# A change to a kernel

A Trainium2 kernel in raw Bass. Each change is traced through the code before it is run; then its result is given, and at the end why.

## The inputs

From the reference program:

~~~python
D_MODEL = 1024
BATCH = 1
SEQ = 2048
DEPTH = 1
D_MIX = D_MODEL
D_HYENA = D_MIX // 2
D_POOL = D_MIX - D_HYENA
HYENA_ORDER = 2
SHORT_CONV = 3
FILTER_EMB = 33
FILTER_HIDDEN = 64
FILTER_INNER = 2
DECAY_TARGET = 1e-2
FAST_DECAY_PCT = 0.3
SLOW_DECAY_PCT = 1.5
POOL_WINDOWS = (2, 4, 8, 16)
N_POOL_GROUPS = len(POOL_WINDOWS)
POOL_GROUP = D_POOL // N_POOL_GROUPS
D_HY_STREAMS = (HYENA_ORDER + 1) * D_HYENA
D_IN_PROJ = D_HY_STREAMS + D_HYENA + 2 * D_POOL
DEEPNORM_ALPHA = (2.0 * DEPTH) ** 0.25
DEEPNORM_BETA = (8.0 * DEPTH) ** -0.25
LN_EPS = 1e-5
kernel_name = "hybrid_hyena_pool_adaln_deepnorm_encoder"
_drawn_inputs = setup_inputs
def setup_inputs(seed: int = 0) -> dict:
    key = jax.random.key(seed)
    ks = jax.random.split(key, 21)
    f32 = jnp.float32
    def nrm(k, shape, scale):
        return jax.random.normal(k, shape, f32) * scale
    n = DEPTH
    return {
        "x": nrm(ks[0], (BATCH, SEQ, D_MODEL), 1.0),
        "c": nrm(ks[1], (BATCH, D_MODEL), 1.0),
        "w_ada": nrm(ks[2], (n, D_MODEL, 3 * D_MODEL), 0.5 * D_MODEL ** -0.5),
        "b_ada": nrm(ks[3], (n, 3 * D_MODEL), 0.02),
        "w_in": nrm(ks[4], (n, D_MODEL, D_IN_PROJ), D_MODEL ** -0.5),
        "b_in": nrm(ks[5], (n, D_IN_PROJ), 0.02),
        "conv_w": nrm(ks[6], (n, SHORT_CONV, D_HY_STREAMS), SHORT_CONV ** -0.5),
        "conv_b": nrm(ks[7], (n, D_HY_STREAMS), 0.02),
        "filt_w1": nrm(ks[8], (n, FILTER_EMB, FILTER_HIDDEN), FILTER_EMB ** -0.5),
        "filt_b1": nrm(ks[9], (n, FILTER_HIDDEN), 0.1),
        "filt_w_inner": nrm(ks[10], (n, FILTER_INNER, FILTER_HIDDEN, FILTER_HIDDEN), FILTER_HIDDEN ** -0.5),
        "filt_b_inner": nrm(ks[11], (n, FILTER_INNER, FILTER_HIDDEN), 0.1),
        "filt_w_out": nrm(ks[12], (n, FILTER_HIDDEN, HYENA_ORDER * 2 * D_HYENA),
                          FILTER_HIDDEN ** -0.5 * (SEQ / 8.0) ** -0.5),
        "filt_freq": 1.0 + nrm(ks[13], (n, FILTER_HIDDEN), 0.1),
        "hyena_bias": nrm(ks[14], (n, HYENA_ORDER, D_HYENA), 1.0),
        "pool_w": nrm(ks[15], (n, N_POOL_GROUPS, POOL_GROUP, POOL_GROUP), POOL_GROUP ** -0.5),
        "pool_scale": 1.0 + nrm(ks[16], (n, D_POOL), 0.1),
        "w_out": nrm(ks[17], (n, D_MIX, D_MODEL), D_MIX ** -0.5 * DEEPNORM_BETA),
        "b_out": nrm(ks[18], (n, D_MODEL), 0.02),
        "ln_g": 1.0 + nrm(ks[19], (n, D_MODEL), 0.05),
        "ln_b": nrm(ks[20], (n, D_MODEL), 0.02),
    }
def setup_inputs(seed=0):
    import zlib
    import numpy as np
    out = dict(_drawn_inputs(seed))
    spreads = {}
    factors = {'b_in': 3.832, 'pool_scale': 8.0, 'b_out': 8.0, 'ln_b': 2.95}
    for name, (base, spread) in spreads.items():
        noise = np.random.default_rng([zlib.crc32(name.encode()), seed]).standard_normal(out[name].shape)
        drawn = base * np.exp(spread * noise) if base else spread * noise
        out[name] = jnp.asarray(drawn.astype(out[name].dtype))
    for name, factor in factors.items():
        out[name] = (out[name] * factor).astype(out[name].dtype)
    return out
~~~

## The kernel

This version passes the check below. Parts that the changes do not touch are left out, as marked.

~~~python
from contextlib import ExitStack
import math
import numpy as np
import concourse.bass as bass
from concourse import mybir
F32 = mybir.dt.float32
F32R = mybir.dt.float32r
ALU = mybir.AluOpType
ACT = mybir.ActivationFunctionType
P = 128
D = 1024
L = 2048
DH = 512
NF = 2 * L
KT = D // P
PROJ = 3 * DH + DH + 2 * DH
EMB, HID = 33, 64
# ... lines 18 to 20 left out
CH = 512
# ... lines 22 to 29 left out
def _hilo(a, axis):
    hi = _round12(a)
    lo = _round12(np.asarray(a, np.float64) - hi)
    return np.ascontiguousarray(np.stack([hi, lo], axis=axis))
def shape_tables():
    tau = 2 * np.pi
    def row(slot, t1, t2):
        q = slot // 2
        ang = tau * ((q * (64 * t1 + t2)) % NF) / NF
        v = np.where(slot % 2 == 0, np.cos(ang), -np.sin(ang))
        return np.where(slot == 0, 1.0, np.where(slot == 1, 1.0 - 2.0 * (t1 % 2), v))
    p = np.arange(P)
    t1, j = p % 32, p // 32
    slot, jo = p // 2, p % 2
    g = np.arange(GS)[:, None, None]
    same = (j[:, None] % 2) == jo[None, :]
    parts = [row(slot[None, None, :], t1[None, :, None] + 32 * h, 16 * j[None, :, None] + g) * same for h in range(2)]
    w1s = _hilo(parts[0], 2)
    apart = np.array([0, 3, 1, 2])
    ahead, behind = (row(slot[None, None, :], t1[None, :, None] + 32 * h, 16 * apart[j][None, :, None] + g) * same
# ... lines 50 to 54 left out
    for jj in range(2):
        mine = same & ((j // 2) == jj)[:, None]
        back[:, :, jj, :] = (np.where(mine, parts[0], 0.0) * (2.0 / NF)).transpose(0, 2, 1)
# ... lines 58 to 65 left out
    first = np.zeros((P, P))
    first[0:64, 0:32], first[0:64, 64:96] = np.cos(a0), -np.sin(a0)
    first[0:64, 64] = 1.0 - 2.0 * (n % 2)
    first[64:128, 32:64], first[64:128, 96:128] = np.cos(a32), -np.sin(a32)
    first_inv = first.T.copy()
# ... lines 71 to 106 left out
    for gi, win in enumerate(WINDOWS):
# ... lines 108 to 112 left out
    return {
        "t_w1f": w1f, "t_w1s": w1s, "t_iw1": iw1,
        "t_kgen": _hilo(of_filter(gen), 1), "t_kfirst": _hilo(of_filter(first), 1),
        "t_fwd": _hilo(forward((first, gen)), 2), "t_inv": _hilo(backward((first_inv, gen.T)), 2),
# ... lines 117 to 120 left out
def laid_out(given):
    wl = np.zeros((P, 3, P), np.float32)
    for half in range(2):
        rows, cols = slice(EMB * half, EMB * half + EMB), slice(HID * half, HID * half + HID)
        wl[rows, 0, cols] = given["filt_w1"][0]
        wl[cols, 1:3, cols] = given["filt_w_inner"][0].transpose(1, 0, 2)
    net = np.stack([given["filt_b1"][0], *given["filt_b_inner"][0], given["filt_freq"][0]], 1)
    cols = np.concatenate([np.concatenate([net, net], 0), given["c"][0].reshape(KT, P).T,
                           given["b_ada"][0, 0:2 * D].reshape(2 * KT, P).T], 1)
# ... lines 130 to 133 left out
    return {"t_wl": wl, "t_cols": np.ascontiguousarray(cols), "t_rows": np.ascontiguousarray(np.concatenate(per_row, 1)),
            "t_xt": np.ascontiguousarray(given["x"][0].T),
            "t_win": np.ascontiguousarray(given["w_in"][0].reshape(KT, P, PROJ // P, P).transpose(2, 1, 0, 3))}
def mm3(nc, out, w, m, start, stop):
    nc.tensor.matmul(out, w[0], m[0], start=start, stop=False, skip_group_check=True)
    nc.tensor.matmul(out, w[0], m[1], start=False, stop=False, skip_group_check=True)
    return nc.tensor.matmul(out, w[1], m[0], start=False, stop=stop, skip_group_check=True)
# ... lines 141 to 144 left out
def after(eng, sem, count):
    if not (isinstance(count, int) and count <= 0):
        eng.wait_ge(sem, count)
U = 4
def at(it, b, ring):
    it, b = it + b // U, b % U
    return b % ring, (U // ring) * it + b // ring
def pipeline(eng, units, steps, peel=(0,)):
    bodies = units // U
    steps = [step if len(step) == 3 else (*step, 2) for step in steps]
    first = max(1, *(-(-(lag + start) // U) for _, lag, start in steps))
    steps = [step[:2] for step in steps]
    def body(it, count=U):
        for b in range(count):
# ... lines 159 to 162 left out
    while it < bodies:
        if it < first or it in peel:
# ... lines 165 to 171 left out
    body(bodies, max(lag for _, lag in steps))
class Scope:
# ... lines 174 to 183 left out
    def sb(self, name, shape, dt=F32):
        return self.ctx.enter_context(self.nc.sbuf_tensor(f"{self.tag}_{name}", shape, dt, side=self.side))
    def ps(self, name, shape):
        return self.ctx.enter_context(self.nc.psum_tensor(f"{self.tag}_{name}", shape, F32))
    def sem(self, name):
        sem = self.nc.alloc_semaphore(f"{self.tag}_{name}")
# ... lines 190 to 211 left out
def front(nc, t, fl, tabs, scale1, shift, rows):
# ... lines 213 to 216 left out
    with Scope(nc, "net") as s:
        feat = s.sb("feat", [P, L // 2])
        wl = s.sb("wl", [P, 3, P])
        cols = s.sb("cols", [P, 28])
        arg = s.sb("arg", [P, 2, CH])
        turn = s.sb("turn", [P, 2, CH])
        h = s.sb("h", [P, 2, CH])
        wa = s.sb("wa", [P, KT, 3 * D])
        acc = s.sb("acc", [P, 2 * D])
        wraw = s.sb("wraw", [P, 2, DH])
        c_silu = s.sb("c_silu", [P, KT])
# ... lines 228 to 233 left out
        ones_set, cols_in, net_in, step, split_hi, split_lo = (
            s.sem(n) for n in ("ones_set", "cols_in", "net_in", "step", "split_hi", "split_lo"))
        lin_done, arg_done, turn_done, fold_done, sin_done = (
            s.sems(n) for n in ("lin_done", "arg_done", "turn_done", "fold_done", "sin_done"))
        w_in, g_in = s.sems("w_in", KT), s.sems("g_in", KT)
        wraw_in, whi_done, wlo_done = (s.sem(n) for n in ("wraw_in", "whi_done", "wlo_done"))
# ... lines 240 to 244 left out
        def _(sp):
# ... lines 246 to 252 left out
            for k in range(4, KT):
# ... lines 254 to 257 left out
            for k in range(KT):
# ... lines 259 to 261 left out
            for half in range(2):
                sp.wait_ge(whi_done, 1)
                sp.wait_ge(wlo_done, 1)
                sp.dma_start(f32(fl.wfil[1][64 - 64 * half:128 - 64 * half, :, :, :]),
                             f32(fl.wfil[0][64 * half:64 * half + 64, :, :, :])).then_inc(fl.crossed, 16)
# ... lines 267 to 272 left out
        def _(pool):
# ... lines 274 to 280 left out
        def _(pe):
# ... lines 282 to 293 left out
            for k in range(KT):
                pe.wait_ge(g_in[k], 16)
                for q in range(2):
                    mm = nc.tensor.matmul(ps_gate[0:1, q, :], c_silu[:, k:k + 1],
                                          wa[:, k, 2 * D + q * CH:2 * D + (q + 1) * CH], start=k == 0, stop=k == KT - 1,
                                          skip_group_check=True)
            mm.then_inc(gate_summed, 1)
            pe.wait_ge(ones_set, 1)
            pe.wait_ge(acc_done, KT)
            for j in range(16):
                mm = nc.tensor.matmul(ps_cols[:, j:j + 1], acc[:, j * P:(j + 1) * P], ones[:, :], start=True, stop=True,
                                      skip_group_check=True)
            mm.then_inc(vec_done, 1)
        @block.vector
        def _(dve):
# ... lines 309 to 320 left out
            for layer in range(3):
                for a in range(2):
# ... lines 323 to 325 left out
                    nc.vector.tensor_scalar(arg[:, a, :], ps[:, a, :], cols[:, layer:layer + 1], cols[:, 3:4],
                                            ALU.add, ALU.mult).then_inc(arg_done[a], 1)
                for a in range(2):
                    dve.wait_ge(turn_done[a], 2 * layer + 2)
                    for c in (C1, C2):
                        nc.vector.scalar_tensor_tensor(out=arg[:, a, :], in0=turn[:, a, :], scalar=-c,
# ... lines 332 to 337 left out
            for a in range(2):
                gs = slice(4 * a, 4 * a + 4)
# ... lines 340 to 343 left out
            nc.vector.tensor_tensor(fl.wfil[0][:, 1, :, :], wraw[:, :, :], f32(fl.wfil[0][:, 0, :, :]),
                                    ALU.subtract).then_inc(wlo_done, 1)
            for k in range(3, KT):
# ... lines 347 to 352 left out
            nc.vector.tensor_tensor(shift[:, :], ps_cols[:, 0:8], cols[:, 12:20], ALU.add).then_inc(cols_done, 1)
            nc.vector.scalar_tensor_tensor(out=scale1[:, :], in0=ps_cols[:, 8:16], scalar=1.0, in1=cols[:, 20:28],
# ... lines 355 to 358 left out
        def _(act):
            act.dma_start(cols[:, :], t["t_cols"][:, :]).then_inc(cols_in, 16)
            act.wait_ge(cols_in, 16)
            nc.scalar.activation(c_silu[:, :], cols[:, 4:12], ACT.Silu).then_inc(silu_done, 1)
            for layer in range(3):
                for a in range(2):
                    act.wait_ge(arg_done[a], layer + 1)
                    nc.scalar.activation(turn[:, a, :], arg[:, a, :], ACT.Copy, scale=1.0 / (2 * math.pi),
                                         bias=MAGIC).then_inc(turn_done[a], 1)
                    act.wait_ge(turn_done[a], 2 * layer + 1)
                    nc.scalar.activation(turn[:, a, :], turn[:, a, :], ACT.Copy, bias=-MAGIC).then_inc(turn_done[a], 1)
# ... lines 370 to 372 left out
            for a in range(2):
                gs = slice(4 * a, 4 * a + 4)
# ... lines 375 to 379 left out
def staggered(units, *steps):
    for n in range(units + max(lag for _, lag in steps)):
        for step, lag in steps:
# ... lines 383 to 388 left out
def filter_stage1(nc, t, tabs, fl, kseq, pj, owner):
    with Scope(nc, "fs1", cleared_with=owner) as s:
# ... lines 391 to 401 left out
        def _(sp):
# ... lines 403 to 413 left out
        def _(pool):
# ... lines 415 to 419 left out
        def _(pe):
            def gen(n):
# ... lines 422 to 427 left out
                for part, (a, b) in enumerate(((0, 0), (0, 1), (1, 0))):
                    for h in range(2):
                        hs = slice(64 * h, 64 * h + 64)
                        mm = nc.tensor.matmul(gen_ps[r][:, h, :], fl.hfil[hs, a, i, :], fl.wfil[x][hs, b, o, :],
                                              start=part == 0, stop=part == 2 and (m > 0 or h == 1), skip_group_check=True)
                if m == 0:
                    mm = nc.tensor.matmul(gen_ps[r][:, 0, :], fl.e0[:, :], fl.bias[0:1, o, :], start=False, stop=True,
                                          skip_group_check=True)
                mm.then_inc(gen_done[r], 1)
            def stage1(n):
# ... lines 438 to 441 left out
                for h in range(2):
                    for part, (a, k) in enumerate(((0, khi), (0, klo), (1, khi))):
                        for jj in range(2):
                            js = slice(64 * jj, 64 * jj + 64)
                            mm = nc.tensor.matmul(s1_ps[r][:, jj, :], fl.tab[m % 3][js, h, a, :], k[r3][js, h, :],
                                                  start=h == 0 and part == 0, stop=h == 1 and part == 2,
                                                  skip_group_check=True)
                mm.then_inc(s1_done[r], 1)
# ... lines 450 to 453 left out
        def _(dve):
# ... lines 455 to 473 left out
        def _(act):
# ... lines 475 to 482 left out
                after(act, stored[n % 3], 16 * (n // 3))
                nc.scalar.activation(xo[n % 3], s1_ps[n % 2][:, :, :], ACT.Copy).then_inc(evac_done[n % 2], 1)
            def step(n):
                if n == N - 3:
                    pj.w_high(act, 0)
            staggered(N, (high, 0), (step, 2), (evac, 3))
# ... lines 489 to 494 stand in the diff
    return sum(tile < 12 for tile in TILES[:n])
def vx_rows(vx, n):
    return vx.rearrange("(a j) g c -> j a g c", j=4)[:, :, n, :]
# ... lines 498 to 510 stand in the diff
    assert len(at) == 4 * len(TILES) and at == sorted(set(at))
    chunk = {at[q]: q for q in chunks}
    out = {at[q] + 1: q for q in chunks}
# ... lines 514 to 520 stand in the diff
        self.ws = s.sb("ws", [P, KT, P])
        self.whi = [s.sb(f"whi{b}", [P, KT, P], F32R) for b in range(2)]
        self.wlo = [s.sb(f"wlo{b}", [P, KT, P], F32R) for b in range(2)]
        self.row = s.sb("row", [P, L + 2 * PAD])
        self.cv = s.sb("cv", [P, L])
        self.side = s.sb("side", [P, 2, CH])
        self.eye = s.sb("eye", [P, P])
# ... lines 528 to 542 left out
        self.whi_done, self.wlo_done, self.prj_done, self.bank_read = (
            s.sems(n) for n in ("whi_done", "wlo_done", "prj_done", "bank_read"))
    def filter_stored(self, eng, slots):
        for b in slots:
            eng.wait_ge(self.k_stored[b], 16 * len(range(b, 2 * GS, 3)))
    def hold_u(self, s):
        self.uhi = s.sb("uhi", [P, KT, L], F32R)
        self.ulo = s.sb("ulo", [P, KT, L], F32R)
        self.pp = [s.ps(f"pp{c}", [P, CH]) for c in range(2)]
# ... lines 552 to 570 left out
    def high_u(self, act, m):
        tc, k2 = m // 4, m % 4
        act.wait_ge(self.u_done[m % 8], m // 8 + 1)
        self.nc.scalar.activation(self.uhi[:, 2 * k2:2 * k2 + 2, tc * CH:(tc + 1) * CH], self.xt[m % 8][:, :, :],
                                  ACT.Copy).then_inc(self.uhi_done[m % 8], 1)
    def low_u(self, dve, m):
        tc, k2 = m // 4, m % 4
        dve.wait_ge(self.uhi_done[m % 8], m // 8 + 1)
        cols = slice(tc * CH, (tc + 1) * CH)
        self.nc.vector.tensor_tensor(self.ulo[:, 2 * k2:2 * k2 + 2, cols], self.xt[m % 8][:, :, :],
                                     f32(self.uhi[:, 2 * k2:2 * k2 + 2, cols]), ALU.subtract).then_inc(self.ulo_done[m % 8], 1)
# ... lines 582 to 586 left out
    def load_w(self, sp, n):
        if n < len(TILES):
            if n:
                sp.wait_ge(self.wlo_done[(n - 1) % 2], (n - 1) // 2 + 1)
            sp.dma_start(self.ws[:, :, :], self.t["t_win"][TILES[n], :, :, :]).then_inc(self.w_in, 16)
    def w_high(self, act, n):
        if n < len(TILES):
            b = n % 2
            act.wait_ge(self.w_in, 16 * n + 16)
            after(act, self.prj_done[1], 2 * n - 2)
            self.nc.scalar.activation(self.whi[b][:, :, :], self.ws[:, :, :], ACT.Copy).then_inc(self.whi_done[b], 1)
    def w_low(self, dve, n):
        if n < len(TILES):
            b = n % 2
            dve.wait_ge(self.whi_done[b], n // 2 + 1)
# ... lines 602 to 619 stand in the diff
        eng.wait_ge(self.bank_read[q % 2], q // 2 + 1)
    def to_row(self, act, q):
        n, c = q // 4, q % 4
        self.projected(act, q)
        if rows_before(n):
            act.wait_ge(self.row_used, 4 * (rows_before(n) - 1) + min(c + 2, 4))
        col = TILES[n]
        self.nc.scalar.activation(self.row[:, PAD + c * CH:PAD + (c + 1) * CH], self.pp[q % 2][:, :], ACT.Identity,
                                  bias=self.b_in[:, col:col + 1]).then_inc(self.bank_read[q % 2], 1)
# ... lines 629 to 649 left out
class Turned:
    def __init__(self, nc, s, pj, px, first, base):
        self.nc, self.pj, self.first, self.base = nc, pj, first, base
# ... lines 653 to 655 left out
    def conv(self, dve, q):
        if q % 4 == 0:
            for j in range(2):
                after(dve, self.tr_done[j], 2 * (q // 4 - self.first))
        self.pj.conv(dve, q)
    def turn(self, pe, n, part):
        i = n - self.first
        j, use = part % 2, 2 * i + part // 2
        if i == 0 and part == 0:
# ... lines 665 to 668 left out
        for k in range(4):
            mm = self.nc.tensor.transpose(self.px[j][:, k * P:(k + 1) * P], src[:, 4 * part + k, :], self.pj.eye[:, :])
        mm.then_inc(self.tr_done[j], 1)
    def read(self, act, n, part):
        j, use = part % 2, 2 * (n - self.first) + part // 2
# ... lines 674 to 676 left out
    def store(self, sp, vx, n, part):
        i = n - self.first
        j, use = part % 2, 2 * i + part // 2
        sp.wait_ge(self.tr_read[j], use + 1)
        col = P * (self.base + i)
        sp.dma_start(vx[:, 4 * part:4 * part + 4, col:col + P], self.st[j][:, :, :]).then_inc(self.st_stored[j], 16)
# ... lines 683 to 689 left out
class Pairs:
    def __init__(self, nc, s, pj, first, base):
        self.nc, self.pj, self.first, self.base = nc, pj, first, base
# ... lines 693 to 695 left out
    def is_gate(self, q):
        return (q // 4 - self.first) % 2 == 1
    def pair(self, q):
        return (q // 4 - self.first) // 2
    def silu(self, act, q):
# ... lines 701 to 704 left out
        self.nc.scalar.activation(by_group(self.sg[:, c % 2, :]), by_token(self.pj.pp[q % 2][:, :]), ACT.Silu,
                                  bias=self.pj.b_in[:, col:col + 1]).then_inc(self.pj.bank_read[q % 2], 1)
# ... lines 707 to 718 left out
class Gated(Pairs):
# ... lines 720 to 725 left out
    def gate(self, dve, q):
# ... lines 727 to 729 left out
        cols = slice(c * CH, (c + 1) * CH)
        self.nc.vector.tensor_tensor(self.product(c).rearrange("p (g m) -> p g m", g=GS),
                                     self.pj.cv[:, cols].rearrange("p (m g) -> p g m", g=GS),
                                     self.sg[:, c % 2, :].rearrange("p (g m) -> p g m", g=GS),
                                     ALU.mult).then_inc(self.gated[c % 2], 1)
    def post(self, dve, q):
# ... lines 736 to 741 left out
class Pooled(Pairs):
    def __init__(self, nc, s, pj, first, base):
        super().__init__(nc, s, pj, first, base)
# ... lines 745 to 774 left out
        row, step = self.pj.row, self.steps(q)
# ... lines 776 to 808 left out
    def mix(self, pe, q):
# ... lines 810 to 814 left out
        mm3(self.nc, self.px[m % 2][:, :], (self.pwhl[:, 0, i, :], self.pwhl[:, 1, i, :]),
# ... lines 816 to 831 left out
    def post(self, dve, q):
# ... lines 833 to 836 left out
def values_and_filters(nc, t, tabs, pj, kseq, kfreq, vx, yp, pl, plan, owner):
    with Scope(nc, "p1", cleared_with=owner) as s:
        tn = Turned(nc, s, pj, pl.px, 0, 0)
        gen = s.sb("gen", [P, 2, P], F32R)
        first = s.sb("first", [P, 2, P], F32R)
# ... lines 842 to 852 left out
        form_at = {plan.lo + i: range(4 * i, 4 * i + 4) for i in range(4)}
        by_act = ()
        S = N + 2
        def pool_at(step, lag):
            q = plan.due(plan.post, step, lag)
            return q if q is not None and q >= 16 and not pl.is_gate(q) else None
        @block.sync
        def _(sp):
# ... lines 861 to 875 left out
            for step in range(plan.lo, S):
                turned = plan.due(plan.turn, step)
                if turned is not None:
                    for part in range(2):
                        tn.store(sp, vx, turned, part)
                turned = plan.due(plan.turn, step, 1)
                if turned is not None:
                    for part in range(2, 4):
                        tn.store(sp, vx, turned, part)
                if step == plan.lo + 4:
# ... lines 886 to 897 left out
                q = plan.due(plan.chunk, step)
# ... lines 899 to 902 left out
                q = plan.due(plan.post, step, 1)
# ... lines 904 to 910 left out
        def _(pool):
            pool.dma_start(gen[:, :, :], tabs["kgen"][:, :, :]).then_inc(tabs_in, 16)
            pool.dma_start(first[:, :, :], tabs["kfirst"][:, :, :]).then_inc(tabs_in, 16)
# ... lines 914 to 916 left out
        def _(pe):
            def unit(n):
# ... lines 919 to 922 left out
                for i in range(2):
                    w = first if i == 0 and n % NU == 0 else gen
                    mm = mm3(nc, ps[r][:, i, :], (w[:, 0, :], w[:, 1, :]), (ahi[:, i, :], alo[:, i, :]), True, True)
                mm.then_inc(mm_done[r], 1)
            pe.wait_ge(tabs_in, 32)
            for step in range(plan.lo, S):
                if 0 <= step - 1 < N:
                    unit(step - 1)
                turned = plan.due(plan.turn, step)
                if turned is not None:
                    tn.turn(pe, turned, 0)
                    tn.turn(pe, turned, 1)
                if pool_at(step, 2) is not None:
                    if pool_at(step, 2) == 16:
# ... lines 937 to 953 stand in the diff
                act.wait_ge(a_in[n % 2], 16 * (n // 2) + 16)
                if n:
                    act.wait_ge(mm_done[(n - 1) % 2], (n - 1) // 2 + 1)
                nc.scalar.activation(ahi[:, :, :], a[n % 2][:, :, :], ACT.Copy).then_inc(hi_done, 1)
            def evac(n):
                act.wait_ge(mm_done[n % 2], n // 2 + 1)
# ... lines 960 to 963 left out
            for step in range(plan.lo, S):
# ... lines 965 to 977 left out
                turned = plan.due(plan.turn, step, 1)
# ... lines 979 to 981 left out
                turned = plan.due(plan.turn, step)
# ... lines 983 to 1003 left out
                q = plan.due(plan.chunk, step)
# ... lines 1005 to 1007 left out
        def _(dve):
# ... lines 1009 to 1020 left out
            for step in range(plan.lo, S):
# ... lines 1022 to 1027 left out
                if step == plan.lo + 4:
# ... lines 1029 to 1037 left out
                q = plan.due(plan.chunk, step)
                if q is not None and q % 4 == 2:
                    pj.w_low(dve, q // 4 + 1)
                q = plan.due(plan.post, step)
                if q is not None:
# ... lines 1043 to 1048 left out
                    else:
                        pl.post(dve, q)
def signal_stage1(nc, tabs, pj, vx, xseq, yp, pl, plan, owner):
    with Scope(nc, "p2", cleared_with=owner) as s:
# ... lines 1053 to 1062 left out
        def pool_at(step, lag):
            q = plan.due(plan.post, step, lag)
            return q if q is not None and not pl.is_gate(q) else None
        @block.sync
        def _(sp):
# ... lines 1068 to 1079 left out
            for step in range(plan.lo, S):
# ... lines 1081 to 1084 left out
                q = plan.due(plan.chunk, step)
                if q is not None and q % 4 == 2:
                    pj.load_w(sp, q // 4 + 2)
                q = plan.due(plan.post, step, 1)
# ... lines 1089 to 1094 left out
        def _(pe):
            def unit(n):
# ... lines 1097 to 1101 left out
                for part, (w, m) in enumerate(((0, zhi), (0, zlo), (1, zhi))):
                    for jj in range(2):
                        js = slice(64 * jj, 64 * jj + 64)
                        mm = nc.tensor.matmul(ps[r][:, jj, :], tab[n % 3][js, w, :], m[r][js, :],
                                              start=part == 0, stop=part == 2, skip_group_check=True)
                mm.then_inc(mm_done[r], 1)
            for step in range(plan.lo, S):
                if 0 <= step - 1 < GS:
# ... lines 1110 to 1119 stand in the diff
                act.wait_ge(z_in[n % 3], 16 * (n // 3) + 16)
                after(act, mm_done[n % 2], n // 2)
                nc.scalar.activation(zhi[n % 2][:, :], z[n % 3][:, :], ACT.Copy).then_inc(hi_done[n % 2], 1)
            def evac(n):
                act.wait_ge(mm_done[n % 2], n // 2 + 1)
                after(act, stored[n % 3], 16 * (n // 3))
                nc.scalar.activation(xo[n % 3][:, 0, :], ps[n % 2][:, 0, :], ACT.Copy).then_inc(out0[n % 2], 1)
            for step in range(plan.lo, S):
# ... lines 1128 to 1138 left out
                q = plan.due(plan.chunk, step)
# ... lines 1140 to 1142 left out
        def _(dve):
# ... lines 1144 to 1152 left out
            for step in range(plan.lo, S):
# ... lines 1154 to 1159 left out
                q = plan.due(plan.chunk, step)
                if q is not None and q % 4 == 2:
                    pj.w_low(dve, q // 4 + 1)
                q = plan.due(plan.post, step)
                if q is not None:
                    pl.post(dve, q)
def spectrum_product(nc, tag, tabs, t, pj, xseq, kfreq, bseq, gt, g2, plan, owner, vx=None, tail=None):
    with Scope(nc, tag, cleared_with=owner) as s:
# ... lines 1168 to 1188 left out
        S = max(NU + 2, plan.hi)
        @block.sync
        def _(sp):
# ... lines 1192 to 1215 left out
            for step in range(plan.lo, S):
# ... lines 1217 to 1220 left out
                turned = plan.due(plan.turn, step, 1)
                if turned is not None:
                    for part in range(2, 4):
                        tn.store(sp, vx, turned, part)
                turned = plan.due(plan.turn, step)
                if turned is not None:
                    for part in range(2):
                        tn.store(sp, vx, turned, part)
                if 0 <= step - 1 < NU:
                    store(step - 1)
                q = plan.due(plan.chunk, step)
                if q is not None and q % 4 == 2:
                    pj.load_w(sp, q // 4 + 2)
                q = plan.due(plan.post, step, 1)
                if not tn and q is not None and gt.is_gate(q):
                    gt.store(sp, g2, q)
                if tail and step == NU - 3:
                    sp.wait_ge(pj.wlo_done[1], len(TILES) // 2)
# ... lines 1239 to 1247 left out
        def _(pool):
# ... lines 1249 to 1251 left out
        def _(pe):
            def fwd(n):
# ... lines 1254 to 1256 left out
                for i in (1, 0):
                    after(pe, swap_done, 2 * n - i)
                    k = 0 if n == 0 and i == 0 else 1
                    mm = mm3(nc, u_ps[:, i, :], (fwd_tab[:, k, 0, :], fwd_tab[:, k, 1, :]),
                             (ahi[:, i, :], alo[:, i, :]), True, True)
                    mm.then_inc(u_done, 1)
            def inv(n):
# ... lines 1264 to 1267 left out
                for i in range(2):
                    k = 0 if n == 0 and i == 0 else 1
                    mm = mm3(nc, b_ps[:, i, :], (inv_tab[:, k, 0, :], inv_tab[:, k, 1, :]),
                             (yhi[:, i, :], ylo[:, i, :]), True, True)
                mm.then_inc(b_done, 1)
            for step in range(plan.lo, S):
                if 0 <= step < NU:
                    fwd(step)
                turned = plan.due(plan.turn, step)
# ... lines 1277 to 1292 stand in the diff
                if n < NU:
                    act.wait_ge(a_in[n % 2], 16 * (n // 2) + 16)
                    after(act, u_done, 2 * n)
                    nc.scalar.activation(ahi[:, :, :], a[n % 2][:, :, :], ACT.Copy).then_inc(ahi_done, 1)
            def swap(n):
                after(act, y_done, n)
                for i in (1, 0):
# ... lines 1300 to 1311 left out
            for step in range(plan.lo, S):
# ... lines 1313 to 1315 left out
                turned = plan.due(plan.turn, step)
# ... lines 1317 to 1320 left out
                if q is not None:
                    if q < 4 * gt.first:
# ... lines 1323 to 1325 left out
                turned = plan.due(plan.turn, step, 1)
# ... lines 1327 to 1333 left out
                q = plan.due(plan.chunk, step)
# ... lines 1335 to 1337 left out
        def _(dve):
# ... lines 1339 to 1371 left out
            for step in range(plan.lo, S):
# ... lines 1373 to 1375 left out
                q = plan.due(plan.chunk, step)
# ... lines 1377 to 1381 left out
                q = plan.due(plan.post, step)
                if q is not None:
                    if q == 4 * gt.first:
                        for j in range(2):
                            dve.wait_ge(tn.tr_done[j], 8)
                    if q < 4 * gt.first:
                        tn.conv(dve, q)
                    else:
                        gt.post(dve, q)
                if 0 <= step < NU:
                    ylow(step)
def between_orders(nc, tabs, pj, vx, bseq, xseq, gt, g2, plan, owner):
    with Scope(nc, "p4", cleared_with=owner) as s:
# ... lines 1395 to 1411 left out
        S = max(GS + 4, plan.hi)
        @block.sync
        def _(sp):
# ... lines 1415 to 1441 left out
            for step in range(plan.lo, S):
# ... lines 1443 to 1449 left out
                q = plan.due(plan.chunk, step)
                if q is not None and q % 4 == 2:
                    pj.load_w(sp, q // 4 + 2)
                q = plan.due(plan.post, step, 1)
# ... lines 1454 to 1458 left out
        def _(pe):
            def inv(n):
# ... lines 1461 to 1464 left out
                for m in range(2):
                    mm = mm3(nc, z_ps[r][:, :], (itab[r][:, m, 0, :], itab[r][:, m, 1, :]),
                             (xhi[:, m, :], xlo[:, m, :]), m == 0, m == 1)
                mm.then_inc(inv_done[r], 1)
            def fwd(n):
# ... lines 1470 to 1474 left out
                for part, (w, m) in enumerate(((0, zhi), (0, zlo), (1, zhi))):
                    for jj in range(2):
                        js = slice(64 * jj, 64 * jj + 64)
                        mm = nc.tensor.matmul(s_ps[r][:, jj, :], ftab[r][js, w, :], m[r][js, :],
                                              start=part == 0, stop=part == 2, skip_group_check=True)
                mm.then_inc(fwd_done[r], 1)
# ... lines 1481 to 1493 stand in the diff
                act.wait_ge(x_in[n % 2], 16 * (n // 2) + 16)
                if n:
                    act.wait_ge(inv_done[(n - 1) % 2], (n - 1) // 2 + 1)
                nc.scalar.activation(xhi[:, :, :], x[n % 2][:, :, :], ACT.Copy).then_inc(xhi_done, 1)
            def zhigh(n):
                r, used = n % 2, n // 2
# ... lines 1500 to 1507 left out
            for step in range(plan.lo, S):
# ... lines 1509 to 1517 left out
                q = plan.due(plan.chunk, step)
# ... lines 1519 to 1521 left out
        def _(dve):
# ... lines 1523 to 1544 left out
            for step in range(plan.lo, S):
# ... lines 1546 to 1553 left out
                q = plan.due(plan.chunk, step)
                if q is not None and q % 4 == 2:
                    pj.w_low(dve, q // 4 + 1)
                q = plan.due(plan.post, step)
                if q is not None:
                    gt.post(dve, q)
class Tail:
    def __init__(self, nc, t, s, pj, bseq, rows):
        self.nc, self.t, self.pj, self.bseq, self.rows = nc, t, pj, bseq, rows
# ... lines 1563 to 1575 left out
def inverse_and_output(nc, t, tabs, pj, gt, tail, g2, yp, out, owner):
    with Scope(nc, "end", cleared_with=owner) as s:
# ... lines 1578 to 1582 left out
        whl = s.sb("whl", [P, 2, KT, D], F32R)
# ... lines 1584 to 1589 left out
        yhi, ylo = pj.whi, pj.wlo
# ... lines 1591 to 1602 left out
        whi_done, wlo_done = (s.sems(n, 4) for n in ("whi_done", "wlo_done"))
# ... lines 1604 to 1617 left out
        def _(sp):
# ... lines 1619 to 1626 left out
            def load_w(i):
                after(sp, wlo_done[i % 4], i // 4)
# ... lines 1629 to 1639 left out
            def store(n):
# ... lines 1641 to 1645 left out
                cols = slice(CH if n == GS - 1 else 0, D)
                sp.dma_start(grouped_rows(out, n)[:, cols], o[r][:, cols]).then_inc(stored[r], 16)
# ... lines 1648 to 1657 left out
            for i in range(5, KT):
# ... lines 1659 to 1679 left out
        def _(pool):
            nc.gpsimd.memset(eps[:, :], LN_EPS).then_inc(eps_set, 1)
        @block.tensor
        def _(pe):
            def inv(n):
# ... lines 1685 to 1688 left out
                for m in range(2):
                    mm = mm3(nc, z_ps[r][:, :], (tab[n % 4][:, m, 0, :], tab[n % 4][:, m, 1, :]),
                             (xhi[r][:, m, :], xlo[r][:, m, :]), m == 0, m == 1)
                mm.then_inc(inv_done[r], 1)
            def turn(n):
# ... lines 1694 to 1696 left out
                for k in range(4):
                    mm = nc.tensor.transpose(t_ps[r][:, k, :], z[r][:, k * P:(k + 1) * P], order[:, :])
                mm.then_inc(tr_done[r], 1)
            def product(n, ks, start, stop):
                r = n % 2
                for h in range(2):
                    cols = slice(h * CH, (h + 1) * CH)
                    for k in ks:
                        mm = mm3(nc, ps[r][:, h, :], (yhi[r][:, k, :], ylo[r][:, k, :]),
                                 (whl[:, 0, k, cols], whl[:, 1, k, cols]), start and k == ks[0], stop and k == ks[-1])
                    if n == GS - 1 and stop and h == 0:
                        mm.then_inc(half_done, 1)
                return mm
            pe.wait_ge(order_in, 16)
            def pooled(n):
                r = n % 2
                if n == 0:
                    for b in range(4):
                        pe.wait_ge(wlo_done[b], 1)
                pe.wait_ge(plo_done[r], n // 2 + 1)
                after(pe, sum_done[r], n // 2)
                product(n, range(4, KT), True, False).then_inc(pooled_in[r], 1)
            for step in range(-2, GS):
                if 0 <= step + 1 < GS:
                    turn(step + 1)
                if step + 2 < GS:
                    inv(step + 2)
                if step >= 0:
                    r = step % 2
                    if step == 0:
                        for b in range(4):
                            pe.wait_ge(wlo_done[b], 2)
# ... lines 1729 to 1733 left out
        def _(act):
# ... lines 1735 to 1764 left out
            for step in range(-3, GS + 1):
# ... lines 1766 to 1778 left out
                if step == -1:
                    for i in range(4, KT):
# ... lines 1781 to 1786 left out
        def _(dve):
# ... lines 1788 to 1793 left out
            def w_low(i):
                dve.wait_ge(whi_done[i % 4], i // 4 + 1)
                nc.vector.tensor_tensor(whl[:, 1, k_order[i], :], wf[i % 4], f32(whl[:, 0, k_order[i], :]),
                                        ALU.subtract).then_inc(wlo_done[i % 4], 1)
# ... lines 1798 to 1824 left out
            def norm(n):
                r, used = n % 2, n // 2
                STEPS = 5
                done = [STEPS * used]
                def then(ins):
                    ins.then_inc(step_done[r], 1)
                    done[0] += 1
                    dve.wait_ge(step_done[r], done[0])
                last = n == GS - 1
                parts = [slice(0, CH), slice(CH, D)] if last else [slice(0, D)]
# ... lines 1835 to 1839 left out
                for i, cols in enumerate(parts):
# ... lines 1841 to 1844 left out
                    nc.vector.tensor_tensor(o[r][:, cols], acc[:, cols], gate[:, cols], ALU.mult).then_inc(weighed[r], 1)
                    dve.wait_ge(weighed[r], used + 1 + i)
                    nc.vector.tensor_tensor(res[r][:, cols], o[r][:, cols], res[r][:, cols],
# ... lines 1848 to 1856 left out
                for cols in parts:
                    nc.vector.scalar_tensor_tensor(out=res[r][:, cols], in0=res[r][:, cols], scalar=mv[r][:, 0:1],
                                                   in1=ln_g[:, cols], op0=ALU.subtract, op1=ALU.mult).then_inc(scaled[r], 1)
# ... lines 1860 to 1865 left out
                assert done[0] == STEPS * (used + 1)
                for i, cols in enumerate(parts):
                    dve.wait_ge(scaled[r], used + 1 + i)
                    nc.vector.scalar_tensor_tensor(out=o[r][:, cols], in0=res[r][:, cols], scalar=sm[r][:, 3:4],
                                                   in1=ln_b[:, cols], op0=ALU.mult,
                                                   op1=ALU.add).then_inc(half_out if last and i == 0 else o_done[r], 1)
            for step in range(-3, GS + 1):
# ... lines 1873 to 1886 left out
                if step == -1:
                    gated_rows(0)
                    for i in range(4, KT):
# ... lines 1890 to 1896 left out
def encoder_layer(nc, t, out):
# ... lines 1898 to 1906 left out
    rows = scratch("rows", [2, D])
    tabs = {n: t["t_" + n] for n in ("w1f", "kgen", "kfirst", "fwd", "inv")}
    for n in ("w1s", "iw1"):
        tabs[n] = scratch("own_" + n, list(t["t_" + n].shape))
    with Scope(nc, "all") as s:
        scale1 = s.sb("scale1", [P, KT])
# ... lines 1913 to 1923 stand in the diff
                    fl = Filters(nc, f)
                    front(nc, t, fl, tabs, scale1, shift, rows)
                    pj = Projection(nc, t, u, w, scale1, shift)
                    filter_stage1(nc, t, tabs, fl, kseq, pj, w)
                held = Scope(nc, "u")
                pj.hold_u(held)
# ... lines 1930 to 1946 left out
def kernel(**inputs):
# ... lines 1948 to 1954 left out
    for name, a in {**given, **shape_tables(), **laid_out(given)}.items():
# ... lines 1956 to 1961 left out
~~~

## The check

Each version is built for the chip and then run in the instruction-level simulator with its race detector on. The run must end, and the outputs must be finite and agree with the reference within bounds. A version can fail by a data race, a semaphore race, a deadlock, NaN or inf, wrong values, a read of memory that it has not written, or a refusal by the build. The simulator fills memory that was never written with NaN and refuses most reads of bytes that still belong to an earlier tile. The race detector takes semaphore waits and drains, with what follows from them, as order. Queue order serves between TensorE's matmuls and transposes, except in the row-tile case below; on another engine it does not order a compute instruction's write after an earlier compute instruction's read, whatever the distance. It also counts as data races, when nothing orders them, two engines on one PSUM bank and 32-partition quadrant, reads included; two matmuls from different row tiles of one tiling mode into one bank and quadrant; and two Pool instructions in which different Q7 cores both read or both write the same 16 partitions, the cores being counted from each operand's start partition. A wait on an engine's compute instruction covers its earlier compute instructions. Most reads of SBUF or PSUM bytes last written under another tensor's name are refused, padding included.

## Change 1, to the kernel above

~~~diff
--- before.py
+++ after.py
@@ -489,6 +489,7 @@
 TILES = (0, 1, 2, 3, 16, 20, 17, 21, 18, 22, 19, 23, 4, 5, 6, 7, 8, 12, 9, 13, 10, 14, 11, 15)
 def through_row(tile):
     return tile < 12 or 16 <= tile < 20
+QUARTERS = 4
 def rows_before(n):
     return sum(through_row(tile) for tile in TILES[:n])
 def convs_before(n):
@@ -498,13 +499,20 @@
 class Steps:
     def __init__(self, lo, hi, first, tables):
         self.lo, self.hi = lo, hi
-        self.chunk, self.out, self.post, self.turn = ({g - first + lo: x for g, x in table.items()} for table in tables)
+        self.chunk, self.out, self.post, self.turn, self.parts = (
+            {g - first + lo: x for g, x in table.items()} for table in tables)
     def due(self, table, step, lag=0):
         return table.get(step - lag) if step < self.hi else None
+    def quarters(self, step):
+        parts = self.parts.get(step, []) if step < self.hi else []
+        return parts[:2], parts[2:]
 def plan_steps(*stages):
-    spans, at, first = [], [], 0
-    for lo, hi, slots in stages:
-        at += [first + slot - lo for slot in slots]
+    spans, at, parts, first, done = [], [], {}, 0, 0
+    for lo, hi, counts in stages:
+        for i, count in enumerate(counts):
+            parts[first + i] = [divmod(done + k, QUARTERS) for k in range(count)]
+            at += [first + i for _, part in parts[first + i] if part == QUARTERS - 1]
+            done += count
         spans.append((lo, hi, first))
         first += hi - lo
     chunks = range(len(at))
@@ -514,7 +522,7 @@
     post = {(at[q + 1] + 1 if q % 4 < 3 else at[q] + 2): q for q in chunks}
     turn = {g + 1: q // 4 for g, q in post.items() if q % 4 == 3 and TILES[q // 4] < 8}
     assert len(post) == len(at) and max(post) < first
-    return [Steps(*span, (chunk, out, post, turn)) for span in spans]
+    return [Steps(*span, (chunk, out, post, turn, parts)) for span in spans]
 class Projection:
     def __init__(self, nc, t, s, xin, scale1, shift):
         self.nc, self.t, self.scale1, self.shift = nc, t, scale1, shift
@@ -602,18 +610,19 @@
             after(dve, self.prj_done[1], 2 * n - 2)
             self.nc.vector.tensor_tensor(self.wlo[b][:, :, :], self.ws[:, :, :], f32(self.whi[b][:, :, :]),
                                          ALU.subtract).then_inc(self.wlo_done[b], 1)
-    def half_chunk(self, pe, q, half):
-        n, c, b, bank = q // 4, q % 4, q // 4 % 2, q % 2
-        if half == 0:
-            if c == 0:
-                pe.wait_ge(self.wlo_done[b], n // 2 + 1)
-            after(pe, self.bank_read[bank], q // 2)
-        cols = slice(c * CH, (c + 1) * CH)
-        for k in range(4 * half, 4 * half + 4):
-            mm = mm3(self.nc, self.pp[bank][:, :], (self.whi[b][:, k, :], self.wlo[b][:, k, :]),
-                     (self.uhi[:, k, cols], self.ulo[:, k, cols]), k == 0, k == KT - 1)
-        if half == 1:
-            mm.then_inc(self.prj_done[bank], 1)
+    def quarter_chunks(self, pe, quarters):
+        for q, part in quarters:
+            n, c, b, bank = q // 4, q % 4, q // 4 % 2, q % 2
+            if part == 0:
+                if c == 0:
+                    pe.wait_ge(self.wlo_done[b], n // 2 + 1)
+                after(pe, self.bank_read[bank], q // 2)
+            cols = slice(c * CH, (c + 1) * CH)
+            for k in range(2 * part, 2 * part + 2):
+                mm = mm3(self.nc, self.pp[bank][:, :], (self.whi[b][:, k, :], self.wlo[b][:, k, :]),
+                         (self.uhi[:, k, cols], self.ulo[:, k, cols]), k == 0, k == KT - 1)
+            if part == QUARTERS - 1:
+                mm.then_inc(self.prj_done[bank], 1)
     def projected(self, eng, q):
         eng.wait_ge(self.prj_done[q % 2], q // 2 + 1)
     def was_read(self, eng, q):
@@ -937,17 +946,16 @@
                         for j in range(2):
                             pe.wait_ge(tn.tr_read[j], 8)
                     pl.mix(pe, pool_at(step, 2))
-                q = plan.due(plan.chunk, step)
-                if q is not None:
-                    if q < 4:
+                early, late = plan.quarters(step)
+                for q, part in early:
+                    if q < 4 and part == 0:
                         for m in range(4 * q, 4 * q + 4):
                             pe.wait_ge(pj.ulo_done[m % 8], m // 8 + 1)
-                    pj.half_chunk(pe, q, 0)
+                pj.quarter_chunks(pe, early)
                 if turned is not None:
                     tn.turn(pe, turned, 2)
                     tn.turn(pe, turned, 3)
-                if q is not None:
-                    pj.half_chunk(pe, q, 1)
+                pj.quarter_chunks(pe, late)
         @block.scalar
         def _(act):
             def high(n):
@@ -1110,10 +1118,9 @@
                     unit(step - 1)
                 if pool_at(step, 2) is not None:
                     pl.mix(pe, pool_at(step, 2))
-                q = plan.due(plan.chunk, step)
-                if q is not None:
-                    pj.half_chunk(pe, q, 0)
-                    pj.half_chunk(pe, q, 1)
+                early, late = plan.quarters(step)
+                pj.quarter_chunks(pe, early)
+                pj.quarter_chunks(pe, late)
         @block.scalar
         def _(act):
             def high(n):
@@ -1277,16 +1284,14 @@
                 if turned is not None:
                     tn.turn(pe, turned, 0)
                     tn.turn(pe, turned, 1)
-                q = plan.due(plan.chunk, step)
-                if q is not None:
-                    pj.half_chunk(pe, q, 0)
+                early, late = plan.quarters(step)
+                pj.quarter_chunks(pe, early)
                 if 0 <= step - 1 < NU:
                     inv(step - 1)
                 if turned is not None:
                     tn.turn(pe, turned, 2)
                     tn.turn(pe, turned, 3)
-                if q is not None:
-                    pj.half_chunk(pe, q, 1)
+                pj.quarter_chunks(pe, late)
         @block.scalar
         def _(act):
             def ahigh(n):
@@ -1481,13 +1486,11 @@
             for step in range(plan.lo, S):
                 if 0 <= step < GS:
                     inv(step)
-                q = plan.due(plan.chunk, step)
-                if q is not None:
-                    pj.half_chunk(pe, q, 0)
+                early, late = plan.quarters(step)
+                pj.quarter_chunks(pe, early)
                 if 0 <= step - 3 < GS:
                     fwd(step - 3)
-                if q is not None:
-                    pj.half_chunk(pe, q, 1)
+                pj.quarter_chunks(pe, late)
         @block.scalar
         def _(act):
             def xhigh(n):
@@ -1913,11 +1916,11 @@
         shift = s.sb("shift", [P, KT])
         with Scope(nc, "prj") as u:
             vf, sig, sp1, btw, sp2 = plan_steps(
-                (-5, 33, range(-4, 33)),
-                (-1, 17, [-1, 0, 1, 2, 4, 5, 6, 8, 9, 10, 12, 14, 16]),
-                (-1, 18, range(-1, 18)),
-                (-1, 19, [-1, 0, 2, 4, 6, 8, 10, 11, 12, 14, 16, 17, 18]),
-                (-1, 20, [-1, 0, 1, 2, 4, 5, 6, 8, 9, 10, 12, 13, 15, 16]))
+                (-5, 33, [0] + 36 * [4]),
+                (-1, 17, [4, 4] + 11 * [3] + [4, 3, 2, 2]),
+                (-1, 18, 19 * [4]),
+                (-1, 19, [4, 4, 3, 3, 2, 3, 2, 3, 3, 2, 3, 2, 3, 3, 2, 2, 3, 3, 2, 0]),
+                (-1, 20, [4, 4] + 15 * [3] + [4, 3]))
             with Scope(nc, "xin", "right") as w:
                 with Scope(nc, "flt", "right", w) as f:
                     w.ring = [w.sb(f"xt{b}", [P, 2, CH]) for b in range(2)]
~~~

### Trace

1. Hunks in order.
- `QUARTERS = 4` is added.
- `Steps` gains `parts` and `quarters(step)`, which splits a step's list into its first two and the rest. `plan_steps` takes quarter counts instead of slots.
- The `Steps(...)` construction passes `parts`.
- `half_chunk` becomes `quarter_chunks`, touching banks `pp[0..1]`, `whi`/`wlo`, `uhi`/`ulo` and semaphores `wlo_done`, `bank_read`, `prj_done`.
- The PE loops of p1, p2, the spectrum stages and p4 call it.
- The five count lists replace the slot lists.

2. Do the totals fill 96 chunks? vf gives 36*4 = 144 quarters. sig gives 8+33+4+3+2+2 = 52. sp1 gives 76. btw runs 4, 8, 11, 14, 16, 19, 21, 24, 27, 29, 32, 34, 37, 40, 42, 44, 47, 50, 52, 52. sp2 gives 8+45+7 = 60. The sum is 384 = 96*4, so `len(at) == 4 * len(TILES)` holds. Stage ends fall at 144, 196, 272, 324 and 384, all multiples of 4, so no chunk crosses two scopes. No count exceeds 4, so each step finishes at most one chunk and `at` has no repeats.

3. Does each chunk keep its accumulation group? Quarter `part` covers k = 2*part and 2*part+1. Start is `k == 0` (part 0) and stop is `k == KT - 1` (k=7, part 3). All three matmuls of k=0 go through `mm3`, where only the first has start. The next chunk uses the other bank by `q % 2`, so its start does not clear the open group's bits, since the Trainium skill's PSUM page limits that clearing to the output's own bank. `prj_done` rises once per chunk, after part 3; operands and shapes are unchanged.

4. Can part 0, now issued a step early, wait for something later? It waits on `bank_read[bank]` reaching `q // 2`, meaning chunk q-2 was read. That read runs on ACT in step at[q-2]+1. In sig the ends are: step -1 chunk 0, 0 chunk 1, 2 chunk 2 (stage-relative), 3 chunk 3, 4 chunk 4, 6 chunk 5. Step 3 holds 3:2, 3:3 in early and 4:0 in late. Chunk 4 needs chunk 2's read, which is due in step 3 as well. In p2 `unit` and `mix` stand before both parts on PE. In the spectrum stages `inv(step - 1)` stands before late, and in p4 `fwd(step - 3)` does. The same-step starts are always third or fourth in the list: in sp2 step 16 the list is parts 1, 2, 3, 0, and in sig the 41 to 45 step likewise. The ACT lines in between are left out; nothing printed makes that read wait for work behind late.

5. Weights: part 0 of tile n waits `wlo_done[b]` for n//2+1. `w_low(n)` runs on DVE in the step of chunk 4(n-1)+2, which precedes at[4n-1], the earliest step where tile n can start. `w_high` waits `prj_done[1]` for 2n-2, covering tile n-2's readers of the same buffer. Closed by those two waits.

6. vf: counts are 0 at step -5, then 4 at -4 to 31. `early` is parts 0 and 1, and the `ulo_done` waits fire at part 0 of q < 4, before `quarter_chunks`. This equals the former halves. sp1 is all fours, also equal.

7. Row reuse: `to_row(q)` at at[q]+1 waits for `row_used` of `min(c + 2, 4)` for the previous row tile. For c=0 it needs a post at at[4n-2]+1, for c=1 at[4n-1]+1, for c=2 at[4n-1]+2. All are no later than at[q]+1, as `at` strictly rises.

8. Are the posts distinct and inside the plan? Keys are at[q+1]+1, or at[q]+2 at c=3; a following c=0 posts at at[q+2]+1 from its predecessor's viewpoint, at least one beyond. The stage lengths are 38, 18, 19, 20 and 21, so `first` ends at 116 and sp2 begins at global 95 with local lo = -1. sp2's list has 2+15+2 = 19 entries, so its last entry is global 113, local 17. The cumulative count reaches 60 only there: 4, 8, 11, ..., 53 at local 15, 57 at 16, 60 at 17. So at[95] = 113 and its post is 115, local 19. `max(post) < first` gives 115 < 116 and passes.

9. Who consumes post with lag 1? SP in `spectrum_product` runs `q = plan.due(plan.post, step, 1)` and then `gt.store(sp, g2, q)` for gate chunks. Chunk 95 is tile index 23, TILES[23] = 15. The gated pairs occupy indices 16 to 23, and (23-16) % 2 = 1, so it is a gate chunk. Its store is looked up at step 20. `due` returns None unless `step < self.hi`, and hi is 20. The loop is `range(plan.lo, S)` with `S = max(NU + 2, plan.hi)`; a larger S does not help, because `due` still refuses step 20.

10. Was that so before? The old last slot was 16: post at 18, store at 19, which is below 20. The loop itself issued chunk 95's store, so the unchanged lines elsewhere have no need of a second one. In other stages a post in the last step is picked up by the next stage, whose table holds every global key and whose first step looks up lo-1; the exception is sig, since sp1 skips the gate store (`if not tn`). After sp2 no plan is passed: `inverse_and_output` takes `gt` and `g2` but no `Steps`.

11. What does the missing store do? The DVE product for chunk 95 is formed at step 19, but its DMA to `g2` and the completion increment never occur. The end stage reads `g2` in DRAM. The DMA page of the Trainium skill says a DMA reading what an earlier DMA wrote must wait for that DMA's completion semaphore. The passing code therefore needs a wait covering the last store, a count that includes chunk 95. The exact line is left out. With one store absent that wait stays 16 short and the reading queue stops, leaving the output stage behind it. Were there no such count, `g2` would be read unwritten.

12. Remaining place: the SP wait at NU-3 for `wlo_done[1]` reaching 12 needs `w_low(23)`, in chunk 90's step: 40 quarters are reached at local 11, formerly 10. DVE does not wait for the `g2` store there, so nothing is added.

13. Weighing: grouping, banks and weights hold. The certain fault is sp2's last chunk finishing at 17 instead of 16, which pushes its gate store to step 20, outside the plan. A hang in the end stage on the stored count is forecast; an unwritten read of `g2` is the lesser alternative, since the wait line is not visible.

Verdict before the run: it deadlocks (chance of passing: 8 in 100).

### Result

The version deadlocked.

~~~text
DeadlockException: Deadlock detected!
simulate(): machine quiescent with 13 timeline(s) still parked — deadlock:
  Core 0: SP is stuck at I-10168 (DMACopy, kernel.py:1637): prj_stored_c3 (Sem184) is 48 and must be >= 64. Everything found on this core that adds to it has run; SP I-8692 (DMACopy, kernel.py:724) is the last in program order.
  Core 0: ACT is stuck at I-11413 (EventSemaphore, just before kernel.py:1743): tail_x_in2 (Sem187) is 0 and must be >= 16. SP I-10172 (DMACopy, kernel.py:1572) would add 16, but comes 4 instructions after I-10168, where SP is stuck; 3 more instructions would add to it.
  Core 0: PL is stuck at I-12331 (EventSemaphore, just before kernel.py:182): barrier_Pool_Activation_PE_DVE_SP_gather (Sem96) is 0 and must be >= 4. ACT I-12322 (Drain, just after kernel.py:1765) would add 1, but comes 138 instructions after I-11413, where ACT is stuck; 7 more instructions would add to it.
  Core 0: PE is stuck at I-10385 (Matmult, kernel.py:1701): end_z_done1 (Sem140) is 0 and must be >= 1. ACT I-11428 (Activation, kernel.py:1748) would add 1, but comes 8 instructions after I-11413, where ACT is stuck; 7 more instructions wo
~~~

## Trying a fix

Steps 9 to 11 found this: chunk 95's store falls at sp2 step 20, which `due` refuses. `prj_stored_c3` wants 64, one 16 for each of four gate tiles, and holds 48. SP parks at I-10168; the other printed waits follow. Chunk 95 must end by step 16.

~~~diff
--- before.py
+++ after.py
@@ -1921,5 +1921,5 @@
                 (-1, 18, 19 * [4]),
                 (-1, 19, [4, 4, 3, 3, 2, 3, 2, 3, 3, 2, 3, 2, 3, 3, 2, 2, 3, 3, 2, 0]),
-                (-1, 20, [4, 4] + 15 * [3] + [4, 3]))
+                (-1, 20, [4, 4] + 12 * [3] + 4 * [4]))
             with Scope(nc, "xin", "right") as w:
                 with Scope(nc, "flt", "right", w) as f:
~~~

The list still sums to 60, now over 18 steps: chunks 92 to 95 end at steps 13 to 16, so chunk 95 posts at 18 and stores at 19. Before step 13 nothing moves; from there each step holds one whole chunk, whose bank was due to be read a step earlier. Chunk 90 stays at 11, before the wait at `NU - 3`. The remaining risk is a race in the end stage that the deadlock hid. Chance of passing: 88 in 100.

The patched version passed the check.

The pass confirms the cure: the dropped store is issued again and the deadlock is gone, though not tried on a chip. The price is that steps 13 to 16 hold four quarters each, so the last four chunks are no longer spread over more than one step. "Chunk 95 must end by step 16" holds only while `hi` stays 20. One 16 per gate tile rests on a left-out line. So does the value of `NU`, and with it the statement that step 11 comes before `NU - 3`. `assert len(post) == len(at) and max(post) < first` could also cover `max(post) + 1`.

## Why change 1 failed

The rule is in the code: `due` answers only for `step < self.hi`, so in the last stage, which no later plan follows, an item's last lagged lookup has to fall below that bound. The assertion on `max(post)` covers the post but not the store one step later. Before the change the last slot, 16, kept the store inside. On a chip (not run) the DMA would be equally absent from the program, so SP would wait for ever.

The trace in hindsight. The forecast of a deadlock was right. Steps 8 and 9 decided it, and they hold. Step 12 has one wrong number: it says chunk 90 stood "formerly 10", but the old slots put chunks 82 to 95 in `sp2`, so chunk 90 had slot 9. Nothing turns on it: chunk 90 stayed at step 11 in the patched version, which passed.

Step 11 rested on a left-out wait line. The message settles it: the count is exactly 16 short, so the alternative of an unwritten read of `g2` falls away. Step 4's check of the ACT order also rested partly on left-out lines. The first run's message shows PE already in the end stage, at line 1701, so it met no such cycle in the stages before.

To carry over. When a change moves the last item of a software-pipelined schedule, follow that item through every lagged consumer (here post, then store with lag 1) and compare each step with the bound after which no stage looks the item up. An assertion on an earlier consumer does not cover the later one.
